# A change to a kernel

A Trainium2 kernel in Tile. Each change is traced through the code before it is run; then its result is given, and at the end why.

## The inputs

From the reference program:

~~~python
D_MODEL = 1024
BATCH = 1
SEQ = 1024
DEPTH = 1
HEAD = 64
D_MIX = D_MODEL
NORM_EPS = 1e-6
RW_WIDTH = D_MIX // 4
RW_HEADS = RW_WIDTH // HEAD
RW_W_RANK = 64
RW_A_RANK = 64
RW_G_RANK = 128
RW_DECAY_SCALE = math.exp(-0.5)
RW_LN_EPS = 64e-5
RW_SIZES = (RW_WIDTH, RW_WIDTH, RW_WIDTH, RW_W_RANK, RW_A_RANK, RW_G_RANK)
RW_PROJ = sum(RW_SIZES)
LRU_WIDTH = D_MIX // 2
LRU_BLOCKS = LRU_WIDTH // HEAD
LRU_CONV = 4
LRU_C = 8.0
LRU_SIZES = (LRU_WIDTH, LRU_WIDTH)
LRU_PROJ = sum(LRU_SIZES)
GLA_WIDTH = D_MIX - RW_WIDTH - LRU_WIDTH
GLA_HEADS = 4
GLA_DV = GLA_WIDTH // GLA_HEADS
GLA_DK = GLA_DV // 2
GLA_KEY_WIDTH = GLA_HEADS * GLA_DK
GLA_GATE_RANK = 16
GLA_GATE_NORM = 16.0
GLA_CHUNK = 64
GLA_SIZES = (GLA_KEY_WIDTH, GLA_KEY_WIDTH, GLA_WIDTH, GLA_GATE_RANK, GLA_WIDTH)
GLA_PROJ = sum(GLA_SIZES)
P_IN = RW_PROJ + LRU_PROJ + GLA_PROJ
D_FF = ((8 * D_MODEL + 3 * 256 - 1) // (3 * 256)) * 256
kernel_name = "hybrid_rwkv7_rglru_gla_block"
~~~

The reference program's inputs, by name, type and shape:

~~~text
x: float32 [1, 1024, 1024]
norm1_g: float32 [1, 1024]
w_in: float32 [1, 1024, 2832]
rw_mu: float32 [1, 1024]
rw_w0: float32 [1, 256]
rw_w_up: float32 [1, 64, 256]
rw_a0: float32 [1, 256]
rw_a_up: float32 [1, 64, 256]
rw_g_up: float32 [1, 128, 256]
rw_k_k: float32 [1, 256]
rw_k_a: float32 [1, 256]
rw_r_k: float32 [1, 4, 64]
rw_ln_g: float32 [1, 256]
rw_ln_b: float32 [1, 256]
lru_conv_w: float32 [1, 4, 512]
lru_conv_b: float32 [1, 512]
lru_wa: float32 [1, 8, 64, 64]
lru_ba: float32 [1, 512]
lru_wx: float32 [1, 8, 64, 64]
lru_bx: float32 [1, 512]
lru_lam: float32 [1, 512]
lru_norm_g: float32 [1, 512]
gla_gk_up: float32 [1, 16, 128]
gla_gk_b: float32 [1, 128]
gla_norm_g: float32 [1, 64]
w_out: float32 [1, 1024, 1024]
norm2_g: float32 [1, 1024]
ffn_w_gate: float32 [1, 1024, 2816]
ffn_w_up: float32 [1, 1024, 2816]
ffn_w_down: float32 [1, 2816, 1024]
final_norm_g: float32 [1024]
~~~

## The kernel

This version passes the check below. Parts that the changes do not touch are left out, as marked.

~~~python
import math
from contextlib import ExitStack
import numpy as np
import concourse.bacc as bacc
import concourse.bass as bass
import concourse.tile as tile
from concourse import mybir
from concourse.bass_utils import run_bass_kernel_spmd
F32 = mybir.dt.float32
F32R = mybir.dt.float32r
AF = mybir.ActivationFunctionType
ALU = mybir.AluOpType
PSUM = bass.MemoryType.PSUM
DRAM = bass.MemoryType.DRAM
P = 128
D = 1024
T = 1024
HT = 512
NK = D // P
DFF = 2816
NF = DFF // P
NIN = 22
KO = (2, 3, 4, 5, 0, 1, 6, 7)
S_DEC = math.exp(-0.5)
VEC_SIZES = (
    ("g1", 8), ("g2", 8), ("gf", 8), ("mu", 8),
    ("w0", 2), ("a0", 2), ("kk", 2), ("ka", 2), ("rk", 2), ("lng", 2), ("lnb", 2),
    ("cw", 16), ("cb", 4), ("ba", 4), ("bx", 4), ("lam", 4), ("lg", 4),
    ("gkb", 1), ("gg", 1),
    ("eps6", 1), ("epsln", 1), ("b0", 1), ("b1", 1), ("hm", 2),
)
VEC = {}
_o = 0
for _n, _s in VEC_SIZES:
    VEC[_n] = _o
    _o += _s
NV = _o
CST_SIZES = (
    ("ident", 128), ("tri2", 128), ("causal", 128), ("mk1", 32), ("mk2", 32),
    ("rs64", 256), ("ones", 128), ("blk", 128), ("cent", 128),
)
CST = {}
_o = 0
for _n, _s in CST_SIZES:
    CST[_n] = (_o, _o + _s)
    _o += _s
NC = _o
ORDER = (
    "R0 H0 a0 l00 b0 k0 l01 a1 L00 c0 l02 X1 P0 b1 p0 "
    "G0 l03 S1 L01 R1 a2 F0 c1 b2 p1 l10 H1 a3 l11 "
    "l13 P1 c2 b3 p2 L10 c3 l12 O0 p3 G1 L11 F1"
).split()
AHEAD = {
    "a0": 5060, "b0": 3000, "a1": 2000, "L00": 1000, "c0": 2250, "b1": 2750, "p0": 100, "G0": 1300,
    "L01": 300, "a2": 1000, "F0": 1940, "c1": 2000, "b2": 3120, "p1": 1000, "a3": 3000, "c2": 2000,
    "b3": 2000, "p2": 880, "L10": 1000, "c3": 2380, "p3": 690, "G1": 330, "L11": 1000, "F1": -70,
}
def hybrid_block(tc, xT, vec, cst, w_in, w_gk, w_ups, lru_w, gk_up, w_out, w_gu, w_dn, outT):
    nc = tc.nc
    V, G, S, PE = nc.vector, nc.gpsimd, nc.scalar, nc.tensor
    with ExitStack() as ctx:
        cp = ctx.enter_context(tc.tile_pool(name="cp", bufs=1, side="left"))
        wp = ctx.enter_context(tc.tile_pool(name="wp", bufs=3, side="left"))
        pm = ctx.enter_context(tc.tile_pool(name="pm", bufs=2, space=PSUM))
        dr = ctx.enter_context(tc.tile_pool(name="dr", bufs=1, space=DRAM))
        vt = cp.tile([P, NV], F32, name="vt")
        ct = cp.tile([P, NC], F32, name="ct")
        ups = cp.tile([P, 512], F32, name="ups")
        gku = cp.tile([32, P], F32, name="gku")
        wgh = cp.tile([P, 8, 32], F32R, name="wgh")
        cdec = cp.tile([P, 4], F32, name="cdec")
        ncdec = cp.tile([P, 4], F32, name="ncdec")
        carry = cp.tile([P, 8], F32, name="carry")
        lhalo = cp.tile([P, 4, 3], F32, name="lhalo")
        lstate = cp.tile([P, 4], F32, name="lstate")
        w0h = cp.tile([P, 4], F32, name="w0h")
        bah = cp.tile([P, 8], F32, name="bah")
        lgh = cp.tile([P, 4], F32, name="lgh")
        cp.tile([P, 24], F32, name="pad_c")
        def vc(n, i=0):
            return vt[:, VEC[n] + i : VEC[n] + i + 1]
        def cc(n):
            return ct[:, CST[n][0] : CST[n][1]]
        ones, blk, cent = cc("ones"), cc("blk"), cc("cent")
        x1d = dr.tile([2, NK, P, HT], F32, name="x1d")
        def split(hi, lo, src, lo_eng):
            S.copy(out=hi, in_=src)
            lo_eng.tensor_tensor(out=lo, in0=src, in1=hi.bitcast(F32), op=ALU.subtract)
        parts = dr.tile([NIN + NK, 2, 2, P, 4, P], F32, name="parts")
        made = set()
        def load_w(src, mt, u, pool=None):
            hi, lo = ((pool or wp).tile([P, 4, P], F32R, name=("v" if pool else "w") + x) for x in "hl")
            with tc.high_priority(offset=500):
# ... lines 94 to 96 left out
                else:
                    made.add((mt, u))
                    raw = wp.tile([P, 4, P], F32, name="wr")
# ... lines 100 to 104 left out
        def mm3(ps, w, mt, xh, xl, pre=(), us=(0, 1), pools=(None, None)):
            src = w[mt - (NIN if mt >= NIN else 0)]
            for u in us:
                hi, lo = pre[u] if u < len(pre) else load_w(src[:, 4 * u : 4 * u + 4], mt, u, pools[u])
                for kk in range(4):
                    k = 4 * u + kk
                    for ww, xx, first, last in ((hi, xh, k == 0, False), (hi, xl, False, False), (lo, xh, False, k == NK - 1)):
                        PE.matmul(out=ps, lhsT=ww[:, kk], rhs=xx(k), start=first, stop=last)
        def rsqrt_exp(out, ps, scale, eps):
            S.activation(out=out, in_=ps, func=AF.Ln, bias=eps, scale=scale)
            S.activation(out=out, in_=out, func=AF.Exp, scale=-0.5)
        yp_ = ExitStack()
        yp = yp_.enter_context(tc.tile_pool(name="yp", bufs=1, side="left"))
        xp_ = ExitStack()
        xp = xp_.enter_context(tc.tile_pool(name="xp", bufs=1, side="left"))
        rp = ExitStack()
        rw = rp.enter_context(tc.tile_pool(name="rw", bufs=1, side="right"))
        rt = rp.enter_context(tc.tile_pool(name="rt", bufs=5, side="right"))
        gl = rp.enter_context(tc.tile_pool(name="gl", bufs=1, side="right"))
        sp_ = ExitStack()
        ps_ = sp_.enter_context(tc.tile_pool(name="ps", bufs=1, space=PSUM))
        def unit(i, shape=(HT,), dt=F32):
            return gl.tile([P, *shape], dt, name=f"u_{i}")
        def prep_ps():
            return ps_.tile([P, HT], F32, name="pi", bufs=2)
        def post_ps():
            return ps_.tile([P, HT], F32, name="pp", bufs=1)
        def mix_ps():
            return ps_.tile([P, HT], F32, name="px", bufs=2)
        def rtt(shape=(2, 256), dt=F32):
            return rt.tile([P, *shape], dt, name="rt", bufs=3)
        def rti(shape=(2, 256), dt=F32):
            return rt.tile([P, *shape], dt, name="ri", bufs=3)
        def rto(shape=(HT,), dt=F32):
            return rt.tile([P, *shape], dt, name="ro", bufs=3)
        def head_sum(src, mat, psf):
            ps = psf()
            PE.matmul(out=ps, lhsT=mat, rhs=src, start=True, stop=True)
            return ps
# ... lines 144 to 157 left out
        def lru_rates():
# ... lines 159 to 175 left out
            V.tensor_scalar(out=ncdec, in0=acc, scalar1=-4.0, scalar2=None, op0=ALU.mult)
        def load_x(h, ks=range(NK)):
            x = ys[h]
            for k in ks:
                nc.sync.dma_start(out=x[:, k, 3:], in_=xT[k, :, h * HT : (h + 1) * HT])
        def split_x(h):
# ... lines 182 to 184 left out
            def square(k):
                sq = rtt((HT,)) if k else acc
                S.activation(out=sq, in_=xk[k], func=AF.Square)
                if k:
                    V.tensor_tensor(out=acc, in0=acc, in1=sq, op=ALU.add)
            for k, x in enumerate(xk):
                a = xp.tile([P, HT], F32R, name=f"xh{k}")
                b = xp.tile([P, HT], F32R, name=f"xl{k}")
# ... lines 193 to 198 left out
            rstd = xp.tile([P, HT], F32, name="rstd")
            def fin():
                ps = head_sum(acc, ones, prep_ps if h else mix_ps)
                rsqrt_exp(rstd, ps, 1.0 / D, vc("eps6"))
            fin()
            return xh, xl, rstd
        def proj(xs, mt, dst):
            xh, xl, rstd = xs
            ps = prep_ps() if mt in (6, 2) and xs[2] is rstd0 else pm.tile([P, HT], F32, name="mm")
            mm3(ps, w_in, mt, lambda k: xh[k], lambda k: xl[k], pre.pop(0) if pre else ())
            with tc.high_priority(offset=500):
                V.tensor_tensor(out=dst, in0=ps, in1=rstd, op=ALU.mult)
        def rw_proj(h, xs):
            pr, pk, pv = (rw.tile([P, 2, HT + 1], F32, name=q) for q in ("pr", "pk", "pv"))
            pw = rw.tile([P, HT + 1], F32, name="pw")
            rw_tiles(xs, {6: pw, 2: pk[:, 0], 3: pk[:, 1], 0: pr[:, 0], 1: pr[:, 1], 4: pv[:, 0], 5: pv[:, 1]})
            return pr, pk, pv, pw
        def rw_proj_g(xs):
            pgl = rw.tile([P, HT + 1], F32, name="pgl")
            rw_tiles(xs, {7: pgl})
            return pgl
        def rw_tiles(xs, dests):
            for mt, t in dests.items():
                proj(xs, mt, t[:, 1:])
                rw_shift(mt, t)
        def rw_shift(mt, t):
            with tc.high_priority(offset=1500):
                S.copy(out=t[:, 0:1], in_=carry[:, mt : mt + 1])
                d = rw.tile([P, HT], F32, name="rd")
                V.tensor_tensor(out=d, in0=t[:, 0:HT], in1=t[:, 1:], op=ALU.subtract)
                S.copy(out=carry[:, mt : mt + 1], in_=t[:, HT : HT + 1])
                V.scalar_tensor_tensor(out=t[:, 1:], in0=d, scalar=vc("mu", mt), in1=t[:, 1:], op0=ALU.mult, op1=ALU.add)
                if mt == 6:
                    S.activation(out=t[0:64, 1:], in_=t[0:64, 1:], func=AF.Tanh)
                if mt == 7:
                    S.activation(out=t[:, 1:], in_=t[:, 1:], func=AF.Tanh, scale=0.5)
                    V.tensor_scalar(out=t[:, 1:], in0=t[:, 1:], scalar1=0.5, scalar2=0.5, op0=ALU.mult, op1=ALU.add)
        hs = lambda hh: slice(64 * hh, 64 * hh + 64)
# ... lines 237 to 240 left out
        def rw_prep(g, pp, y):
# ... lines 242 to 244 left out
            AR = rw.tile([P, 2, 4, 2, 64], F32, name="AR", bufs=2)
            BK = rw.tile([P, 2, 4, 3, 64], F32, name="BK")
            PC = rw.tile([P, 2, 4], F32, name="PC", bufs=2)
            UV = [rw.tile([P, 2, 4, 64], F32, name=f"UV{hh}", bufs=2) for hh in range(2)]
# ... lines 249 to 304 left out
        def rw_inner(pp):
# ... lines 306 to 309 left out
            XL = rw.tile([P, 8, 64], F32, name="XL")
            XK = rw.tile([P, 8, 64], F32, name="XK")
            XR = [rw.tile([P, 8, 64], F32, name=f"XR{hh}", bufs=2) for hh in range(2)]
# ... lines 313 to 323 left out
            BKt = rw.tile([P, 2, 8, 64], F32, name="BKt", bufs=2)
# ... lines 325 to 331 left out
            LP = rti((2, 16, 16))
            Lb, prod = LP[:, 0], LP[:, 1]
            V.tensor_scalar(out=Lb, in0=st[:, :, 0], scalar1=vc("b0"), scalar2=None, op0=ALU.mult)
            V.scalar_tensor_tensor(out=Lb, in0=st[:, :, 1], scalar=vc("b1"), in1=Lb, op0=ALU.mult, op1=ALU.add)
# ... lines 336 to 348 left out
            Tt = rw.tile([P, 8, 64], F32, name="Tt", bufs=2)
            for src, dst in ((Tx, Tm), (Ty, Tt)):
                V.transpose(out=dst.rearrange("p n (b m) -> p m b n", b=4), in_=src.rearrange("p a b c -> p (a b c)"))
            def diag_mm(lhs, rhs, w=32):
                ps = prep_ps()[:, 0 : 8 * w]
                for n in range(8):
                    for hh in range(2):
                        PE.matmul(out=ps[hs(hh), n * w : n * w + w], lhsT=lhs(hh, n), rhs=rhs(hh, n), start=True, stop=True)
                return ps.rearrange("p (n i) -> p n i", i=w)
# ... lines 358 to 372 left out
            MV = rw.tile([P, 8, 64], F32, name="MV")
            S.copy(out=MV, in_=diag_mm(lambda hh, n: XK[ops(hh), n], lambda hh, n: UVn[hh][ops(hh), n], 64))
            return XR, BKt, Tt, MV
        def rw_chain(pp, qq):
# ... lines 377 to 379 left out
            pc = ps_.tile([P, 4, 2, 64], F32, name="pc", bufs=1)
            Ss = []
            py = post_ps().rearrange("p (a c i) -> p a c i", a=2, c=4)
            for c in range(4):
                S0 = state["rw"]
                Ss.append(S0)
                SP = rw.tile([P, 2, 64], F32, name="SP")
                V.tensor_tensor(out=SP, in0=S0, in1=PC[:, :, c].unsqueeze(2).to_broadcast([P, 2, 64]), op=ALU.mult)
                for hp in range(2):
                    for hh in range(2):
                        PE.matmul(out=pc[hs(hh), 0, hp], lhsT=AR[hs(hh), hp, c, 0], rhs=S0[hs(hh), hp], start=True, stop=True)
                R0 = rw.tile([P, 2, 64], F32, name="R0")
                V.tensor_tensor(out=R0, in0=pc[:, 0], in1=MV.rearrange("p (a c) i -> p a c i", a=2)[:, :, c], op=ALU.add)
                for hp in range(2):
                    for hh in range(2):
                        PE.matmul(out=pc[hs(hh), 1, hp], lhsT=Tt[hs(hh), hp * 4 + c], rhs=R0[hs(hh), hp], start=True, stop=True)
                V.tensor_copy(out=UV[0][0:64, :, c], in_=pc[0:64, 1])
                V.tensor_copy(out=UV[1][64:128, :, c], in_=pc[64:128, 1])
                for hp in range(2):
                    for hh in range(2):
                        PE.matmul(out=pc[hs(hh), 2, hp], lhsT=BKt[:, hh, hp * 4 + c], rhs=UV[hh][:, hp, c], start=True, stop=True)
                Sn = rw.tile([P, 2, 64], F32, name="rwS", bufs=3)
                for hp in range(2):
                    V.scalar_tensor_tensor(out=Sn[:, hp], in0=pc[:, 2, hp], scalar=PC[:, hp, c : c + 1], in1=SP[:, hp], op0=ALU.mult, op1=ALU.add)
                state["rw"] = Sn
                if c % 2:
                    for c_ in (c - 1, c):
                        for hp in range(2):
                            for hh in range(2):
                                PE.matmul(out=py[hs(hh), hp, c_], lhsT=UV[hh][:, hp, c_], rhs=XR[hh][:, hp * 4 + c_], start=c_ + hp == 0, stop=False, skip_group_check=True)
                    for c_ in (c - 1, c):
                        for hp in range(2):
                            for hh in range(2):
                                PE.matmul(out=py[hs(hh), hp, c_], lhsT=Ss[c_][hs(hh), hp], rhs=AR[hs(hh), hp, c_, 1], start=False, stop=c_ + hp == 4, skip_group_check=True)
            S.copy(out=ysb, in_=py)
            return ysb.rearrange("p a c i -> p (a c i)")
        def rw_post(g, pp, pgl, ysb, y):
            AR, BK, PC, UV, bonus = pp
            o = 256 * g
            yc = ysb
            sq = rto()
            S.activation(out=sq, in_=yc, func=AF.Square)
            pvv = head_sum(sq, blk, post_ps)
            rsqrt_exp(sq, pvv, 1.0 / 64, vc("epsln"))
            V.tensor_tensor(out=yc, in0=yc, in1=sq, op=ALU.mult)
            for hp in range(2):
                q = slice(hp * 256, hp * 256 + 256)
                V.tensor_scalar(out=yc[:, q], in0=yc[:, q], scalar1=vc("lng", hp), scalar2=vc("lnb", hp), op0=ALU.mult, op1=ALU.add)
            V.tensor_tensor(out=yc.rearrange("p (a b) -> p a b", a=2), in0=yc.rearrange("p (a b) -> p a b", a=2), in1=bonus, op=ALU.add)
            pgt = post_ps()
            for hp in range(2):
                PE.matmul(out=pgt[:, hp * 256 : hp * 256 + 256], lhsT=ups[:, 256 + hp * P : 256 + hp * P + P], rhs=pgl[:, 1 + o : 257 + o], start=True, stop=True)
            V.tensor_tensor(out=y[:, 0:2, 3 + o : 3 + o + 256], in0=pgt.rearrange("p (a b) -> p a b", a=2), in1=yc.rearrange("p (a b) -> p a b", a=2), op=ALU.mult)
        def rw_group(g, pp, pgl, y):
            a = rw_prep(g, pp)
            b = rw_inner(a)
            ysb = rw_chain(a, b)
            rw_post(g, a, pgl(), ysb, y)
        def gla_proj(xs, y):
            xh, xl, rstd = xs
            qk = unit("qk", (2, HT))
            q, k, v, g, gk = qk[:, 0], qk[:, 1], [unit("v0"), unit("v1")], [y[:, 6, 3:], y[:, 7, 3:]], sc[0:32].rearrange("p a b -> p (a b)")
            ps = pm.tile([P, HT], F32, name="mm")
            for kk in range(NK):
                PE.matmul(out=ps[0:32], lhsT=wgh[:, kk], rhs=xh[kk], start=kk == 0, stop=False)
                PE.matmul(out=ps[0:32], lhsT=wgh[:, kk], rhs=xl[kk], start=False, stop=kk == NK - 1)
            V.tensor_tensor(out=gk, in0=ps[0:32], in1=rstd[0:32], op=ALU.mult)
            proj(xs, 16, q)
            proj(xs, 17, k)
# ... lines 449 to 453 left out
        def gla_mix(pp, y):
            q, k, v, gk, g = pp
            ps = mix_ps()
            PE.matmul(out=ps, lhsT=gku, rhs=gk, start=True, stop=True)
            z, e = unit(0), unit(1)
            S.activation(out=z, in_=ps, func=AF.Identity, bias=vc("gkb"))
            V.scalar_tensor_tensor(out=e, in0=z, scalar=-1.0, in1=z, op0=ALU.mult, op1=ALU.min)
            S.activation(out=e, in_=e, func=AF.Exp)
            S.activation(out=e, in_=e, func=AF.Ln, bias=1.0)
            V.scalar_tensor_tensor(out=z, in0=z, scalar=0.0, in1=e, op0=ALU.min, op1=ALU.subtract)
            cs = e
            for i in range(4):
                V.tensor_tensor_scan(out=cs[:, i * P : i * P + P], data0=ones, data1=z[:, i * P : i * P + P], initial=0.0, op0=ALU.mult, op1=ALU.add)
            csv = cs.rearrange("p (c i) -> p c i", i=P)
            em, el, et = (gl.tile([P, 4], F32, name=n) for n in ("em", "el", "et"))
            S.activation(out=em, in_=csv[:, :, 63], func=AF.Exp, scale=1.0 / 16)
            zv = z.rearrange("p (c i) -> p c i", i=P)
            V.tensor_tensor(out=zv, in0=csv, in1=csv[:, :, 63:64].to_broadcast([P, 4, P]), op=ALU.subtract)
            S.activation(out=el, in_=zv[:, :, 127], func=AF.Exp, scale=1.0 / 16)
            V.tensor_tensor(out=et, in0=em, in1=el, op=ALU.mult)
            E1, E2 = unit(2), unit(3)
            S.activation(out=E1, in_=z, func=AF.Exp, scale=1.0 / 16)
            S.activation(out=E2, in_=z, func=AF.Exp, scale=-1.0 / 16)
            V.scalar_tensor_tensor(out=q, in0=q, scalar=32.0 ** -0.5, in1=E1, op0=ALU.mult, op1=ALU.mult)
            V.tensor_tensor(out=k, in0=k, in1=E2, op=ALU.mult)
            hm = vt[:, VEC["hm"] : VEC["hm"] + 2].unsqueeze(2).to_broadcast([P, 2, P])
            for c in range(4):
                cl = slice(c * P, c * P + P)
                c0, c1 = slice(c * P, c * P + 64), slice(c * P + 64, c * P + P)
                pt = mix_ps()
                PE.transpose(out=pt[:, 0:P], in_=k[:, cl], identity=ident)
                for i in range(2):
                    PE.transpose(out=pt[:, P + i * P : 2 * P + i * P], in_=v[i][:, cl], identity=ident)
                tok = unit(2 + c % 2, (3 * P,))
                S.copy(out=tok, in_=pt[:, 0 : 3 * P])
                qb = unit(c % 2, (2, P))
                V.tensor_tensor(out=qb, in0=q[:, cl].unsqueeze(1).to_broadcast([P, 2, P]), in1=hm, op=ALU.mult)
                psc = [mix_ps().rearrange("p (h i) -> p h i", i=P), mix_ps().rearrange("p (h i) -> p h i", i=P)]
                for r in range(2):
                    PE.matmul(out=psc[r][0:64, 0:2], lhsT=k[hs(r), c0], rhs=qb[hs(r)], start=True, stop=True)
                    PE.matmul(out=psc[1 - r][64:128, 0:2, 64:128], lhsT=k[hs(1 - r), c1], rhs=qb[hs(1 - r), :, 64:128], start=True, stop=True)
                for r in range(2):
                    V.tensor_tensor(out=sc[0:64, 2 * r : 2 * r + 2], in0=psc[r][0:64, 0:2], in1=cc("causal")[0:64].unsqueeze(1).to_broadcast([64, 2, P]), op=ALU.mult)
                    V.tensor_tensor(out=sc[64:128, 2 * r : 2 * r + 2, 64:128], in0=psc[r][64:128, 0:2, 64:128],
                                    in1=cc("causal")[64:128, 64:128].unsqueeze(1).to_broadcast([64, 2, 64]), op=ALU.mult)
                S0 = state["gl"]
                Sm = gl.tile([P, 64], F32, name="Sm", bufs=2)
                Sd = gl.tile([P, 64], F32, name="Sd", bufs=2)
                V.tensor_scalar(out=Sm, in0=S0, scalar1=em[:, c : c + 1], scalar2=None, op0=ALU.mult)
                V.tensor_scalar(out=Sd, in0=S0, scalar1=et[:, c : c + 1], scalar2=None, op0=ALU.mult)
                po = mix_ps()
                for e_ in range(2):
                    oc = slice(P * e_, P * e_ + P)
                    for r in range(2):
                        hd = 2 * r + e_
                        PE.matmul(out=po[hs(r), oc], lhsT=tok[:, P + 64 * hd : P + 64 * hd + 64], rhs=sc[:, hd], start=True, stop=False)
                    for r in range(2):
                        PE.matmul(out=po[hs(r), oc], lhsT=Sm[hs(r)], rhs=qb[hs(r), e_], start=False, stop=True)
                for e_ in range(2):
                    S.copy(out=v[e_][:, cl], in_=po[:, P * e_ : P * e_ + P])
                pkv = mix_ps()
                for hd in range(4):
                    r = slice(32 * hd, 32 * hd + 32)
                    PE.matmul(out=pkv[r, 0:64], lhsT=tok[:, 32 * hd : 32 * hd + 32], rhs=tok[:, P + 64 * hd : P + 64 * hd + 64], start=True, stop=True, tile_position=(0, 32 * hd))
                Sn = gl.tile([P, 64], F32, name="glS", bufs=2)
                V.scalar_tensor_tensor(out=Sn, in0=pkv[:, 0:64], scalar=el[:, c : c + 1], in1=Sd, op0=ALU.mult, op1=ALU.add)
                state["gl"] = Sn
            for i in range(2):
                t = unit(1 + 2 * i)
                S.activation(out=t, in_=g[i], func=AF.Tanh, scale=0.5)
                V.tensor_scalar(out=t, in0=t, scalar1=0.5, scalar2=0.5, op0=ALU.mult, op1=ALU.add)
                V.tensor_tensor(out=g[i], in0=g[i], in1=t, op=ALU.mult)
            r = unit("qk", (2, HT))
            for i in range(2):
                sq = unit(2 * i)
                if i:
                    V.tensor_tensor(out=sq, in0=v[i], in1=v[i], op=ALU.mult)
                else:
                    S.activation(out=sq, in_=v[i], func=AF.Square)
                ps = head_sum(sq, blk, mix_ps)
                S.activation(out=r[:, i], in_=ps, func=AF.Ln, bias=vc("eps6"), scale=1.0 / 64)
                V.scalar_tensor_tensor(out=g[i], in0=v[i], scalar=vc("gg"), in1=g[i], op0=ALU.mult, op1=ALU.mult)
            S.activation(out=r, in_=r, func=AF.Exp, scale=-0.5)
            for i in range(2):
                V.tensor_tensor(out=g[i], in0=g[i], in1=r[:, i], op=ALU.mult)
        def lru_proj(i, xs, y):
            xb, gate = y[:, 2 + i], gl.tile([P, HT], F32, name="ga", bufs=2)
            proj(xs, 8 + i, xb[:, 3:])
            proj(xs, 12 + i, gate)
            S.copy(out=xb[:, 0:3], in_=lhalo[:, i])
            S.copy(out=lhalo[:, i], in_=xb[:, HT : HT + 3])
            return xb, gate
        def plus1(out, a, b):
            V.scalar_tensor_tensor(out=out, in0=a, scalar=1.0, in1=b, op0=ALU.add, op1=ALU.mult)
        def lru_mix(p, pp, y):
            it = [(j, 2 * p + j, xb, gate) for j, (xb, gate) in enumerate(pp)]
            out = lambda i: y[:, 2 + i, 3:]
            xc, ig, tt = [], [], []
            for j, i, xb, gate in it:
                ge = unit(2 + j)
                S.activation(out=ge, in_=gate, func=AF.Square, scale=math.sqrt(0.044715))
                plus1(ge, ge, gate)
                S.activation(out=ge, in_=ge, func=AF.Tanh, scale=math.sqrt(2.0 / math.pi))
                plus1(gate, ge, gate)
            for j, i, xb, gate in it:
                lw = gl.tile([P, 2, P], F32, name="lw", bufs=2)
                nc.sync.dma_start(out=lw, in_=lru_w[:, i])
                c = unit(j)
                cw = lambda n: vc("cw", 4 * n + i)
                S.activation(out=c, in_=xb[:, 0:HT], func=AF.Identity, bias=vc("cb", i), scale=cw(0))
                for n in range(1, 4):
                    V.scalar_tensor_tensor(out=c, in0=xb[:, n : n + HT], scalar=cw(n), in1=c, op0=ALU.mult, op1=ALU.add)
                g = unit(2 + j)
                for w, t, b in ((0, out(i), 0), (1, g, 4)):
                    ps = mix_ps()
# ... lines 569 to 573 left out
            for j, i, xb, gate in it:
                t = unit(4 * (1 - j))
                S.activation(out=t, in_=out(i), func=AF.Tanh, scale=cdec[:, i : i + 1], bias=cdec[:, i : i + 1])
                tt.append(t)
            for j, i, xb, gate in it:
                S.activation(out=out(i), in_=out(i), func=AF.Exp, scale=ncdec[:, i : i + 1], bias=ncdec[:, i : i + 1])
                sq = unit(1)
                S.activation(out=sq, in_=out(i), func=AF.Square)
                V.scalar_tensor_tensor(out=tt[j], in0=sq, scalar=1.0, in1=tt[j], op0=ALU.add, op1=ALU.mult)
            for j, i, xb, gate in it:
                S.activation(out=tt[j], in_=tt[j], func=AF.Sqrt, scale=0.25)
# ... lines 585 to 587 left out
                V.tensor_tensor(out=out(i), in0=tt[j], in1=gate, op=ALU.mult)
                sq = unit(2 + j)
                S.activation(out=sq, in_=out(i), func=AF.Square)
                ps = head_sum(sq, blk, mix_ps)
                V.tensor_scalar(out=gate, in0=ps, scalar1=1.0 / 256, scalar2=1e-6, op0=ALU.mult, op1=ALU.add)
        def lru_fin(pp, y):
            for xb, gate in pp:
                S.activation(out=gate, in_=gate, func=AF.Ln)
            for xb, gate in pp:
                S.activation(out=gate, in_=gate, func=AF.Exp, scale=-0.5)
            for i, (xb, gate) in enumerate(pp):
                o = y[:, 2 + i, 3:]
                V.scalar_tensor_tensor(out=o, in0=o, scalar=lgh[:, i : i + 1], in1=gate, op0=ALU.mult, op1=ALU.mult)
        def out_proj(h, y, dst, tmp, ahead=(), fw=None):
            yh, yl = {}, {}
            yh1 = yp.tile([P, NK * (HT + 3)], F32R, name="y0")[:, : NK * HT].rearrange("p (k n) -> p k n", k=NK) if h else None
            with tc.high_priority(offset=500):
                for k in KO:
                    a = yh1[:, k] if h else xp.tile([P, HT], F32R, name=f"xh{k}")
                    b = xp.tile([P, HT], F32R, name=f"xl{k}")
                    split(a, b, y[:, k, 3:], V)
                    yh[k], yl[k] = a, b
            xh, xl = lambda k: yh[KO[k]], lambda k: yl[KO[k]]
            part = []
            for m, alloc in enumerate(ahead):
                part.append(alloc())
                mm3(part[m], w_out, NIN + m, xh, xl, us=(0,))
            for m in range(NK):
                ps = part[m] if m < len(part) else pm.tile([P, HT], F32, name="mm")
                xr = tmp()
                with tc.high_priority(offset=500):
                    nc.sync.dma_start(out=xr, in_=xT[m, :, h * HT : (h + 1) * HT])
                mm3(ps, w_out, NIN + m, xh, xl, us=(1,) if m < len(part) else (0, 1), pools=((fw if h and m == 7 else None), (fw if h and m >= 6 else None)))
                with tc.high_priority(offset=500):
                    dst(m, ps, xr)
        def spill(m, ps, xr):
            V.tensor_tensor(out=xr, in0=ps, in1=xr, op=ALU.add)
            nc.sync.dma_start(out=x1d[0, m], in_=xr)
        ys = [yp.tile([P, NK, HT + 3], F32, name=f"y{h}") for h in range(2)]
        yp.tile([P, 16], F32, name="pad_y")
        with tc.high_priority(offset=20000):
            wz = rw.tile([P, HT], F32, name="rd")
            V.memset(wz, 0.0)
            wps = post_ps()
            for _ in range(2):
                PE.matmul(out=wps, lhsT=wz[:, 0:P], rhs=wz, start=True, stop=True)
        with tc.high_priority(offset=10000):
            S.dma_start(out=vt, in_=vec)
            pre = [[load_w(w_in[6, :, 0:4], 6, 0)]]
            load_x(0, range(2))
            with tc.high_priority(offset=-500):
                pre.append([load_w(w_in[2, :, 0:4], 2, 0)])
            load_x(0, range(2, 4))
            with tc.high_priority(offset=-500):
                pre[0].append(load_w(w_in[6, :, 4:8], 6, 1))
            load_x(0, range(4, NK))
            nc.sync.dma_start(out=ct[:, CST["ones"][0] :], in_=cst[:, CST["ones"][0] :])
            xs = split_x(0)
        rstd0 = xs[2]
        rwS = rw.tile([P, 2, 64], F32, name="rwS", bufs=3)
        V.memset(rwS, 0.0)
        glS = gl.tile([P, 64], F32, name="glS", bufs=2)
        V.memset(glS, 0.0)
        sc = gl.tile([P, 4, P], F32, name="sc")
# ... lines 652 to 655 left out
        def flow(t, fn, *a):
            with tc.high_priority(offset=AHEAD[t]):
                return fn(*a)
        E = {"xs0": xs}
        def step(t):
            h = int(t[1]) if t[0] not in "abcp" else int(t[1]) // 2
            y, xs = ys[h], E.get(f"xs{h}")
            k = t[0]
# ... lines 664 to 691 left out
            elif k == "O":
                out_proj(0, y, spill, lambda: rtt((HT,)))
            elif k == "F":
                flow(t, lru_fin, [E[f"l{h}{j}"] for j in range(4)], y)
# ... lines 696 to 698 left out
        fx = ctx.enter_context(tc.tile_pool(name="fx", bufs=1, side="right"))
        ft = ctx.enter_context(tc.tile_pool(name="ft", bufs=7, side="right"))
        x1 = fx.tile([P, NK, T], F32, name="x1")
        N1, N2 = slice(0, HT), slice(HT, T)
        H2 = NK // 2
        def tmp(dt=F32):
            return ft.tile([P, HT], dt, name="ft")
        SLOT = {}
        XC = {}
        def slot(pool, key, dt=F32R):
            SLOT.setdefault(key, pool)
            return pool.tile([P, HT], dt, name=f"q_{key}")
        def combo(pool, c, k, src, eng):
            hi, lo = (slot(pool, f"{c}{x}{k}") for x in "hl")
            split(hi, lo, src, eng)
            XC.setdefault(c, []).append((hi, lo))
        def sumsq(acc, src, first, eng):
            if first:
                S.activation(out=acc, in_=src, func=AF.Square)
            else:
                sq = tmp()[:, : src.shape[1]]
                S.activation(out=sq, in_=src, func=AF.Square)
                eng.tensor_tensor(out=acc, in0=acc, in1=sq, op=ALU.add)
        def norm2(js, psum):
            acc = tmp()
            for k in range(NK):
                sumsq(acc, x1[:, k, js], k == 0, V)
            def fin():
                ps = psum()
                PE.matmul(out=ps, lhsT=ones, rhs=acc, start=True, stop=True)
                rs = tmp()
                rsqrt_exp(rs, ps, 1.0 / D, vc("eps6"))
                return rs
            return fin
        def normed(k, js, rs):
            xk = x1[:, k, js]
            V.scalar_tensor_tensor(out=xk, in0=xk, scalar=vc("g2", k), in1=rs, op0=ALU.mult, op1=ALU.mult)
            return xk
        for k in range(NK):
            nc.sync.dma_start(out=x1[:, k, N1], in_=x1d[0, k])
        fin0 = norm2(N1, post_ps)
        def first_half():
            rs = fin0()
            for k in range(H2):
                combo(fx, "b11", k, normed(k, N1, rs), V)
            for k in range(H2):
                combo(fx, "b21", k, normed(k + H2, N1, rs), V)
        fw = ctx.enter_context(tc.tile_pool(name="fw", bufs=3, side="right"))
        turn = {"r": 0, "w": 0}
        def raw_w(src, own=None):
            turn["r"] += 1
            a = turn["r"] % 5 < 3 if own is None else not own
            raw = wp.tile([P, 4, P], F32, name="wr") if a else fw.tile([P, 4, P], F32, name="wr2", bufs=2)
            nc.sync.dma_start(out=raw, in_=src)
            return raw
        def split_w(src, eng=G, own=None):
            turn["w"] += 1
            pool, n = (wp, "w") if (turn["w"] % 2 if own is None else not own) else (fw, "v")
            hi, lo = (pool.tile([P, 4, P], F32R, name=n + x) for x in "hl")
            split(hi, lo, src, eng)
            return hi, lo
        def sub(out, a, b, eng, op=ALU.subtract):
            eng.tensor_tensor(out=out, in0=a, in1=b, op=op)
            return out
        def product(ps, w, xc, first):
            hi, lo = w
            for kk, (xh, xl) in enumerate(xc):
                for i, (ww, xx) in enumerate(((hi, xh), (hi, xl), (lo, xh))):
                    PE.matmul(out=ps, lhsT=ww[:, kk], rhs=xx, start=first and kk + i == 0, stop=kk == len(xc) - 1 and i == 2, skip_group_check=True)
        KF = NF // 2
        hd = dr.tile([NF, 2, P, HT], F32, name="hd")
        wd = dr.tile([4, KF, P, HT], F32, name="wd")
        td = dr.tile([4, KF, P, HT], F32, name="td")
        GU = {}
        def prep_gate(f, keep_raw=False, eng=G):
            with tc.high_priority(offset=500):
                a11 = raw_w(w_gu[0, f, :, 0:4])
                w1 = split_w(a11, eng)
                a12 = raw_w(w_gu[0, f, :, 4:8])
                w2 = split_w(a12, eng)
            GU[f] = {"raw": (a11, a12) if keep_raw else None, "w": [w1, w2]}
        fe_ = ExitStack()
        fe = fe_.enter_context(tc.tile_pool(name="fe", bufs=3, side="right"))
        def prep_early(f, h):
            hi, lo = ((fe if f > 1 else fw).tile([P, 4, P], F32R, name="v" + x) for x in "hl")
            split(hi, lo, raw_w(w_gu[0, f, :, 4 * h : 4 * h + 4]), V)
            GU.setdefault(f, {"raw": None, "w": []})["w"].append((hi, lo))
        PRE = 4
        AHEAD_OUT = 6
        def keep(m, ps, xr):
            if m == 3:
                first_half()
            if m == AHEAD_OUT - 1:
                sp_.close()
                E["pf"] = ctx.enter_context(tc.tile_pool(name="pf", bufs=6, space=PSUM))
            if m in (4, 5, 6):
                with tc.high_priority(offset=-20):
                    prep_early(*((2, 0), (2, 1), (3, 0))[m - 4])
            V.tensor_tensor(out=x1[:, m, N2], in0=ps, in1=xr, op=ALU.add)
            nc.sync.dma_start(out=x1d[1, m], in_=x1[:, m, N2])
        bank = lambda: pm.tile([P, HT], F32, name="mm")
        out_proj(1, ys[1], keep, tmp, [bank, bank, prep_ps, prep_ps, mix_ps, mix_ps], fw)
        fx.tile([P, 24], F32, name="pad_f")
        pf = E["pf"]
        bank2 = lambda: pf.tile([P, HT], F32, name="mm2")
        with tc.high_priority(offset=100):
            for f, h in ((0, 0), (0, 1), (1, 0)):
                prep_early(f, h)
        fin1 = norm2(N2, bank2)
        xp_.close()
        yp_.close()
        fy = ctx.enter_context(tc.tile_pool(name="fy", bufs=1, side="left"))
        def gate_p1(f):
            g = GU[f]
            g["a"] = bank2()
            product(g["a"], g["w"][0], XC["b11"], True)
            g["t1"] = tmp()
            S.copy(out=g["t1"], in_=g["a"])
        def gate_p2(f):
            g = GU[f]
            b = bank()
            product(b, g["w"][1], XC["b21"], True)
            V.tensor_tensor(out=g["t1"], in0=b, in1=g["t1"], op=ALU.add)
            S.activation(out=g["t1"], in_=g["t1"], func=AF.Silu)
        def gate_up(f, nxt):
            g = GU.pop(f)
            with tc.high_priority(offset=500):
                a21 = raw_w(w_gu[1, f, :, 0:4])
                a22 = raw_w(w_gu[1, f, :, 4:8])
                s1 = sub(fw.tile([P, 4, P], F32, name="ws"), a21, a22, V, ALU.add)
                w5 = split_w(s1)
                a11, a12 = g["raw"] or (raw_w(w_gu[0, f, :, 0:4]), raw_w(w_gu[0, f, :, 4:8]))
                s2 = sub(fw.tile([P, 4, P], F32, name="ws"), s1, a11, V)
# ... lines 832 to 834 left out
            with tc.high_priority(offset=500):
                w7 = split_w(sub(a21, a11, a21, V))
            product(g["a"], w6, XC["t2"], False)
            t2 = tmp()
            S.copy(out=t2, in_=g["a"])
# ... lines 840 to 842 left out
            with tc.high_priority(offset=500):
                w4 = split_w(a22)
            product(g["a"], w7, XC["t3"], False)
            t3 = tmp()
            S.copy(out=t3, in_=g["a"])
# ... lines 848 to 850 left out
            with tc.high_priority(offset=500):
                w3 = split_w(sub(s2, a12, s2, V))
            product(g["a"], w4, XC["t4"], False)
            V.tensor_tensor(out=g["t1"], in0=g["a"], in1=g["t1"], op=ALU.mult)
            nc.sync.dma_start(out=hd[f, 0], in_=g["t1"])
            product(c, w3, XC["b22"], False)
            V.tensor_tensor(out=t2, in0=c, in1=t2, op=ALU.add)
            S.activation(out=t2, in_=t2, func=AF.Silu)
            V.tensor_tensor(out=t2, in0=t2, in1=t3, op=ALU.mult)
            nc.sync.dma_start(out=hd[f, 1], in_=t2)
            return g["t1"], t2
        def room(k):
            return [x1[:, 4 * (k % 2) + i, N2] for i in range(4)]
        def dn_rows(m0, k):
            return w_dn[k, :, m0 : m0 + 4].rearrange("p m c -> p (m c)")
        def weight_sums(k):
            with tc.high_priority(offset=100):
                a21, a22, a11, a12 = r = room(k)
                for t, src in zip(r, (dn_rows(4, k), dn_rows(4, KF + k), dn_rows(0, k), dn_rows(0, KF + k))):
                    nc.sync.dma_start(out=t, in_=src)
            for i, o, a, b, op in ((0, a22, a21, a22, ALU.add), (2, a21, a11, a21, ALU.subtract), (1, a11, a22, a11, ALU.subtract), (3, a12, a12, a11, ALU.subtract)):
                sub(o, a, b, V, op)
                nc.sync.dma_start(out=wd[i, k], in_=o)
        def hidden_room(k):
            with tc.high_priority(offset=100):
                r = room(k)
                for h in range(2):
                    nc.sync.dma_start(out=r[h], in_=hd[k, h])
            return r
        def hidden_sums(k, r, b21, b22):
            b11, b12, t2, t4 = r
            for i, o, a, b in ((0, b11, b12, b11), (2, b12, b22, b12), (1, t2, b22, b11), (3, t4, b21, t2)):
                sub(o, a, b, V)
                nc.sync.dma_start(out=td[i, k], in_=o)
        def gate_p5(f):
            g = GU[f]
            with tc.high_priority(offset=500):
                a21 = raw_w(w_gu[1, f, :, 0:4])
                a22 = raw_w(w_gu[1, f, :, 4:8])
                s = tmp().rearrange("p (m c) -> p m c", c=P) if f == 3 else fw.tile([P, 4, P], F32, name="ws")
                g["s"] = sub(s, a21, a22, V, ALU.add)
                w = split_w(g["s"], V)
            g["c"] = (bank if f < 2 else bank2)()
            product(g["c"], w, XC["t1"], True)
        def gate_p6(f):
            g = GU[f]
            with tc.high_priority(offset=500):
                w = split_w(sub(g["s"], g["s"], raw_w(w_gu[0, f, :, 0:4]), V), V)
            product(g["a"], w, XC["t2"], False)
            g["t2"] = x1[:, f, N1]
            S.copy(out=g["t2"], in_=g["a"])
        def gate_p7(f):
            g = GU[f]
            with tc.high_priority(offset=500):
                a21 = raw_w(w_gu[1, f, :, 0:4])
                w = split_w(sub(a21, raw_w(w_gu[0, f, :, 0:4]), a21, V), V)
            product(g["a"], w, XC["t3"], False)
            g["t3"] = x1[:, f, N2]
            S.copy(out=g["t3"], in_=g["a"])
            V.tensor_tensor(out=g["t3"], in0=g["c"], in1=g["t3"], op=ALU.add)
# ... lines 911 to 925 left out
        rs = fin1()
# ... lines 927 to 936 left out
        fz = ctx.enter_context(tc.tile_pool(name="fz", bufs=1, side="right"))
# ... lines 938 to 974 left out
        use = {"n": 0}
        def load_t(src, key=None):
            if key is None:
                key = ring[use["n"] % len(ring)]
                use["n"] += 1
            t = slot(SLOT[key], key, F32)
            nc.sync.dma_start(out=t, in_=src)
            return t
        def dn(m0, k):
            return raw_w(w_dn[k, :, m0 : m0 + 4])
        def ws(i, k):
            return raw_w(wd[i, k].rearrange("p (m c) -> p m c", c=P))
        for k in range(NK):
            nc.sync.dma_start(out=x1[:, k, N2], in_=x1d[1, k])
        def down(out, first, wsrc, tsrc, extra=lambda k: None, js=slice(0, HT), own_w=False, open_=lambda m: True):
            for k in range(KF):
                with tc.high_priority(offset=500):
                    t = tsrc(k)
                    hi, lo = wsrc(k) if own_w else split_w(wsrc(k), V)
                    th, tl = (tmp(F32R)[:, : js.stop - js.start] for _ in range(2))
                    split(th, tl, t[:, js], V)
                    extra(k)
                for m in range(4):
                    for i, (ww, xx) in enumerate(((hi, th), (hi, tl), (lo, th))):
                        PE.matmul(out=out(m), lhsT=ww[:, m], rhs=xx, start=first and open_(m) and k + i == 0, stop=k == KF - 1 and i == 2, skip_group_check=True)
        def add_x1(out, m0, js):
            with tc.high_priority(offset=600):
                for m in range(4):
                    xm = x1[:, m0 + m, js]
                    V.tensor_tensor(out=xm, in0=out(m), in1=xm, op=ALU.add)
        def square(acc, js, m, eng):
            xm = x1[:, m, js]
            if m == 0:
                S.activation(out=acc, in_=xm, func=AF.Square)
            else:
                sq = tmp()[:, : js.stop - js.start]
                S.activation(out=sq, in_=xm, func=AF.Square)
                eng.tensor_tensor(out=acc, in0=acc, in1=sq, op=ALU.add)
        def rstd(js, acc):
            n = js.stop - js.start
            ps = bank2()
# ... lines 1016 to 1025 left out
        def spread(dg):
            ps = bank2()[:, : dg.shape[1]]
            PE.matmul(out=ps, lhsT=ones, rhs=dg, start=True, stop=True)
            return ps
        def emit(js, r, ks):
            for k in ks:
                V.scalar_tensor_tensor(out=x1[:, k, js], in0=x1[:, k, js], scalar=vc("gf", k), in1=r, op0=ALU.mult, op1=ALU.mult)
                nc.sync.dma_start(out=outT[k, :, js], in_=x1[:, k, js])
        A = [bank2() for _ in range(4)]
        B = [bank(), bank(), bank2(), bank2()]
# ... lines 1036 to 1046 left out
        Q1, Q2 = slice(0, HT // 2), slice(HT // 2, HT)
        add_x1(lambda m: A[m][:, Q2], 4, Q2)
        acc2, acc1 = tmp(), tmp()
        def sq2(k):
            if k >= 3:
                square(acc2, N2, k - 3, V)
        B = [bank(), bank(), bank2(), bank2()]
        b = B.__getitem__
        down(b, True, lambda k: dn(0, KF + k), lambda k: load_t(hd[KF + k, 0]), sq2)
        add_x1(b, 0, N1)
        W = {}
        wkeys, tkeys = kept[: 2 * KF], kept[2 * KF : 3 * KF]
        T4 = {}
        def t4(k):
            T4[k] = load_t(td[3, k], tkeys[k])
            return T4[k]
        def w21(k):
            hi, lo = (slot(SLOT[q], q).rearrange("p (m c) -> p m c", c=P) for q in wkeys[2 * k : 2 * k + 2])
            split(hi, lo, dn(4, KF + k), V)
            W[k] = hi, lo
            return hi, lo
        st = {}
        def in1(k):
            if k == 1:
                st["d"] = rstd(N2, acc2)
            if k == 3:
                st["r"] = spread(st["d"])
            if 4 <= k <= 7:
                emit(N2, st["r"], (2 * k - 8, 2 * k - 7))
            if k >= 7:
                square(acc1, N1, k - 7, V)
        down(lambda m: A[m][:, Q1], False, w21, t4, in1, Q1, True)
        add_x1(lambda m: A[m][:, Q1], 4, Q1)
        C = [bank(), bank()]
        def in2(k):
            if k in (0, 1):
                for m in (4 + 2 * k, 5 + 2 * k):
                    square(acc1[:, Q1], Q1, m, V)
            if k == 3:
                st["d"] = rstd(Q1, acc1[:, Q1])
            if k == 5:
                st["r"] = spread(st["d"])
            if 6 <= k <= 9:
                emit(Q1, st["r"], (2 * k - 12, 2 * k - 11))
        down(lambda m: C[m // 2][:, m % 2 * 256 : m % 2 * 256 + 256], True, lambda k: W[k], lambda k: T4[k], in2, Q2, True, lambda m: m % 2 == 0)
        for m in range(4):
            S.activation(out=x1[:, m, Q2], in_=x1[:, m, Q2], func=AF.Copy, scale=vc("gf", m))
        for i in range(2):
            xm = x1[:, 4 + 2 * i : 6 + 2 * i, Q2]
            V.tensor_tensor(out=xm, in0=C[i].rearrange("p (m n) -> p m n", m=2), in1=xm, op=ALU.add)
            for m in (4 + 2 * i, 5 + 2 * i):
                square(acc1[:, Q2], Q2, m, V)
        for m in range(4, NK):
            S.activation(out=x1[:, m, Q2], in_=x1[:, m, Q2], func=AF.Copy, scale=vc("gf", m))
        r = spread(rstd(Q2, acc1[:, Q2]))
        rs4 = tmp()[:, : HT // 2]
        S.copy(out=rs4, in_=r)
        for k in range(NK):
            if k >= 6:
                G.tensor_tensor(out=x1[:, k, Q2], in0=x1[:, k, Q2], in1=rs4, op=ALU.mult)
            else:
                V.tensor_tensor(out=x1[:, k, Q2], in0=x1[:, k, Q2], in1=r, op=ALU.mult)
        for i, k in enumerate((0, 2, 6, 4)):
            (nc.sync, S)[i % 2].dma_start(out=outT[k : k + 2, :, Q2].rearrange("k p n -> p k n"), in_=x1[:, k : k + 2, Q2])
def _constants():
    c = np.zeros((P, NC), np.float32)
    def put(n, a):
        c[:, CST[n][0] : CST[n][1]] = a
    p = np.arange(P)
    j64 = p % 64
    i64 = np.arange(64)
    same = (p[:, None] // 64 == p[None, :] // 64).astype(np.float32)
    put("ident", np.eye(P))
    put("blk", same)
    put("ones", 1.0)
    put("cent", np.eye(P) - same / 64.0)
    put("tri2", np.concatenate([j64[:, None] < i64[None], j64[:, None] <= i64[None]], 1))
    put("causal", p[:, None] <= p[None, :])
    r, q = j64[:, None], i64[None]
    put("mk1", ((r // 32 == q // 32) & (r % 32 >= 16))[:, i64 % 32 < 16])
    put("mk2", np.repeat(r >= 32, 32, 1))
    put("rs64", (np.arange(256) % 64 != 0)[None])
    return c
def _lay(i):
    f = lambda n: np.asarray(i[n])[0]
    v = np.zeros((P, NV), np.float32)
    def put(n, a):
        a = np.asarray(a)
        w = a.size // P
        v[:, VEC[n] : VEC[n] + w] = a.reshape(w, P).T
    put("g1", f("norm1_g"))
    put("g2", f("norm2_g"))
    put("gf", i["final_norm_g"])
    put("mu", f("rw_mu"))
    for n, k in (("w0", "rw_w0"), ("a0", "rw_a0"), ("kk", "rw_k_k"), ("ka", "rw_k_a"), ("rk", "rw_r_k"), ("lng", "rw_ln_g"), ("lnb", "rw_ln_b"),
                 ("cw", "lru_conv_w"), ("cb", "lru_conv_b"), ("ba", "lru_ba"), ("bx", "lru_bx"), ("lam", "lru_lam"), ("lg", "lru_norm_g"), ("gkb", "gla_gk_b")):
        put(n, f(k))
    put("gg", np.tile(f("gla_norm_g"), 2))
    v[:, VEC["eps6"]] = 1e-6
    v[:, VEC["epsln"]] = 64e-5
    bp, b4 = np.arange(P) // 32 % 2, np.arange(P) // 8 % 4
    v[:, VEC["hm"] : VEC["hm"] + 2] = np.arange(P)[:, None] // 32 % 2 == np.arange(2)[None]
    v[:, VEC["b0"]] = b4 == 2 * bp
    v[:, VEC["b1"]] = b4 == 2 * bp + 1
    w_in = f("w_in")
    swap = lambda w, ax: np.take(w, np.r_[0:64, 128:192, 64:128, 192:256], axis=ax)
    cols = np.concatenate([w_in[:, : 2048 + 512], swap(w_in[:, 2048 + 528 :], 1)], 1)
    tiled = lambda w: np.ascontiguousarray(w.reshape(w.shape[0] // P, P, w.shape[1] // P, P).transpose(2, 1, 0, 3))
    lw = np.zeros((P, 4, 2, P), np.float32)
    for b in range(8):
        s = slice(64 * (b % 2), 64 * (b % 2) + 64)
        lw[s, b // 2, 0, s] = f("lru_wa")[b]
        lw[s, b // 2, 1, s] = f("lru_wx")[b]
    return (
        np.ascontiguousarray(np.asarray(i["x"])[0].T).reshape(NK, P, T),
        v,
        _constants(),
        tiled(cols),
        np.ascontiguousarray(w_in[:, 2560:2576].reshape(8, P, 16).transpose(1, 0, 2)),
        np.concatenate([np.concatenate([f("rw_w_up"), f("rw_a_up")], 0), f("rw_g_up")], 1),
        lw,
        np.concatenate([f("gla_gk_up")] * 2, 0),
        tiled(np.concatenate([f("w_out")[:768], swap(f("w_out")[768:], 0)], 0))[:, :, KO],
        np.stack([tiled(f("ffn_w_gate")), tiled(f("ffn_w_up"))]),
        np.ascontiguousarray(f("ffn_w_down").reshape(NF, P, NK, P)),
    )
_INS = ("xT", "vec", "cst", "w_in", "w_gk", "w_ups", "lru_w", "gk_up", "w_out", "w_gu", "w_dn")
def kernel(**inputs):
    arrays = _lay(inputs)
    nc = bacc.Bacc("TRN2", target_bir_lowering=False, num_devices=1)
    aps = [nc.dram_tensor(n + "_dram", a.shape, mybir.dt.from_np(a.dtype), kind="ExternalInput").ap() for n, a in zip(_INS, arrays)]
    out = nc.dram_tensor("out_0_dram", (NK, P, T), F32, kind="ExternalOutput").ap()
    with tile.TileContext(nc, schedule_with_timeline_sim=True) as tc:
        hybrid_block(tc, *aps, out)
    r = run_bass_kernel_spmd(nc, [{n + "_dram": a for n, a in zip(_INS, arrays)}], core_ids=[0])
    o = np.asarray(r.results[0]["out_0_dram"])
    return np.ascontiguousarray(o.reshape(D, T).T)[None]
~~~

## The check

Each version is built for the chip and then run in the instruction-level simulator with its race detector on. The run must end, and the outputs must be finite and agree with the reference within bounds. A version can fail by a data race, a semaphore race, a deadlock, NaN or inf, wrong values, a read of memory that it has not written, or a refusal by the build. The simulator fills memory that was never written with NaN and refuses most reads of bytes that still belong to an earlier tile. Tile gives a tile its slot at its first write; tiles of one tag take their slots in the order in which the code first writes them, while other ready work may be reordered; a deadlock over slots is found when the kernel is built. The race detector takes semaphore waits and drains, with what follows from them, as order. Queue order serves between TensorE's matmuls and transposes, except in the row-tile case below; on another engine it does not order a compute instruction's write after an earlier compute instruction's read, whatever the distance. It also counts as data races, when nothing orders them, two engines on one PSUM bank and 32-partition quadrant, reads included; two matmuls from different row tiles of one tiling mode into one bank and quadrant; and two Pool instructions in which different Q7 cores both read or both write the same 16 partitions, the cores being counted from each operand's start partition. A wait on an engine's compute instruction covers its earlier compute instructions. Most reads of SBUF or PSUM bytes last written under another tensor's name are refused, padding included.

## Change 1, to the kernel above

~~~diff
--- before.py
+++ after.py
@@ -27,7 +27,7 @@
     ("w0", 2), ("a0", 2), ("kk", 2), ("ka", 2), ("rk", 2), ("lng", 2), ("lnb", 2),
     ("cw", 16), ("cb", 4), ("ba", 4), ("bx", 4), ("lam", 4), ("lg", 4),
     ("gkb", 1), ("gg", 1),
-    ("eps6", 1), ("epsln", 1), ("b0", 1), ("b1", 1), ("hm", 2),
+    ("eps6", 1), ("epsln", 1), ("b0", 1), ("b1", 1),
 )
 VEC = {}
 _o = 0
@@ -476,7 +476,7 @@
             S.activation(out=E2, in_=z, func=AF.Exp, scale=-1.0 / 16)
             V.scalar_tensor_tensor(out=q, in0=q, scalar=32.0 ** -0.5, in1=E1, op0=ALU.mult, op1=ALU.mult)
             V.tensor_tensor(out=k, in0=k, in1=E2, op=ALU.mult)
-            hm = vt[:, VEC["hm"] : VEC["hm"] + 2].unsqueeze(2).to_broadcast([P, 2, P])
+            h32 = lambda hd: slice(32 * hd, 32 * hd + 32)
             for c in range(4):
                 cl = slice(c * P, c * P + P)
                 c0, c1 = slice(c * P, c * P + 64), slice(c * P + 64, c * P + P)
@@ -486,12 +486,13 @@
                     PE.transpose(out=pt[:, P + i * P : 2 * P + i * P], in_=v[i][:, cl], identity=ident)
                 tok = unit(2 + c % 2, (3 * P,))
                 S.copy(out=tok, in_=pt[:, 0 : 3 * P])
-                qb = unit(c % 2, (2, P))
-                V.tensor_tensor(out=qb, in0=q[:, cl].unsqueeze(1).to_broadcast([P, 2, P]), in1=hm, op=ALU.mult)
                 psc = [mix_ps().rearrange("p (h i) -> p h i", i=P), mix_ps().rearrange("p (h i) -> p h i", i=P)]
-                for r in range(2):
-                    PE.matmul(out=psc[r][0:64, 0:2], lhsT=k[hs(r), c0], rhs=qb[hs(r)], start=True, stop=True)
-                    PE.matmul(out=psc[1 - r][64:128, 0:2, 64:128], lhsT=k[hs(1 - r), c1], rhs=qb[hs(1 - r), :, 64:128], start=True, stop=True)
+                for hd in (0, 2, 1, 3):
+                    r, e_ = hd // 2, hd % 2
+                    PE.matmul(out=psc[r][0:64, e_], lhsT=k[h32(hd), c0], rhs=q[h32(hd), cl], start=True, stop=True, tile_position=(32 * hd, 0))
+                for hd in (0, 2, 1, 3):
+                    r, e_ = hd // 2, hd % 2
+                    PE.matmul(out=psc[r][64:128, e_, 64:128], lhsT=k[h32(hd), c1], rhs=q[h32(hd), c1], start=True, stop=True, tile_position=(32 * hd, 64))
                 for r in range(2):
                     V.tensor_tensor(out=sc[0:64, 2 * r : 2 * r + 2], in0=psc[r][0:64, 0:2], in1=cc("causal")[0:64].unsqueeze(1).to_broadcast([64, 2, P]), op=ALU.mult)
                     V.tensor_tensor(out=sc[64:128, 2 * r : 2 * r + 2, 64:128], in0=psc[r][64:128, 0:2, 64:128],
@@ -508,7 +509,7 @@
                         hd = 2 * r + e_
                         PE.matmul(out=po[hs(r), oc], lhsT=tok[:, P + 64 * hd : P + 64 * hd + 64], rhs=sc[:, hd], start=True, stop=False)
                     for r in range(2):
-                        PE.matmul(out=po[hs(r), oc], lhsT=Sm[hs(r)], rhs=qb[hs(r), e_], start=False, stop=True)
+                        PE.matmul(out=po[hs(r), oc], lhsT=Sm[h32(2 * r + e_)], rhs=q[h32(2 * r + e_), cl], start=False, stop=True, tile_position=(64 * r + 32 * e_, 64 * r))
                 for e_ in range(2):
                     S.copy(out=v[e_][:, cl], in_=po[:, P * e_ : P * e_ + P])
                 pkv = mix_ps()
@@ -1145,7 +1146,6 @@
     v[:, VEC["eps6"]] = 1e-6
     v[:, VEC["epsln"]] = 64e-5
     bp, b4 = np.arange(P) // 32 % 2, np.arange(P) // 8 % 4
-    v[:, VEC["hm"] : VEC["hm"] + 2] = np.arange(P)[:, None] // 32 % 2 == np.arange(2)[None]
     v[:, VEC["b0"]] = b4 == 2 * bp
     v[:, VEC["b1"]] = b4 == 2 * bp + 1
     w_in = f("w_in")
~~~

### Trace

1. The diff, hunk by hunk.
- Hunk 1 drops `("hm", 2)` from `VEC_SIZES`; `NV` shrinks by 2, and so does `vt`.
- Hunk 2 replaces the `hm` view with `h32`, a slice of 32 partitions.
- Hunk 3 removes `qb` (tags `u_0`, `u_1`) and its VectorE multiply. The four K=64 score matmuls become eight K=32 matmuls into `psc[0]`, `psc[1]` (tag `px`, bufs=2), with `tile_position=(32 * hd, 0)` and `(32 * hd, 64)`.
- Hunk 4 makes the state matmul into `po` K=32, reading `Sm[h32(..)]` and `q[h32(..), cl]`, at `(64 * r + 32 * e_, 64 * r)`.
- Hunk 5 drops the host fill of `hm`.

2. Does removing `hm` move another vector? It is the last entry, so every other `VEC` offset stays. No printed line still names `"hm"`. SBUF use only falls.

3. Is the arithmetic the same? The old mask was `p // 32 % 2 == e_`, so `qb[hs(r), e_]` kept only partitions 64r+32e_ to 64r+32e_+31, which is head `hd = 2 * r + e_`. The new matmul contracts over exactly `h32(hd)`. For hd=3: r=1, e_=1, partitions 96:128, output `psc[1][0:64, 1]`. The evacuation `sc[0:64, 2 * r : 2 * r + 2]` from `psc[1][0:64, 0:2]` puts it in `sc[:, 3]`, as `rhs=sc[:, hd]` expects. The second loop pairs keys `c1` with queries `c1` into `psc[r][64:128, e_, 64:128]`, the region the second evacuation reads. For `po`, `Sm[h32(2r+e_)]` is [32, 64] and `q` is [32, 128], giving [64, 128] in `po[hs(r), oc]`. The sums match the old ones.

4. Are the operands and positions legal? The Trainium skill, "TensorE: Matmul & The Clock Gate", says the tile's row must equal the start partition of `lhsT` and `rhs`, and its column the start partition of the output, at 0, 32, 64 or 96. Score loops: operands start at 32·hd, outputs at 0 and 64. `po`: operands start at 64r+32e_, output at 64r. All agree. Whether the builder takes a 32×64 tile at row 96 is not settled by the printed lines.

5. Who writes the newly read bytes? `q` is `qk[:, 0]`, written by `proj(xs, 16, q)` and scaled in place before the loop; `Sm` is written whole by `V.tensor_scalar(out=Sm, ...)`. Tile orders TensorE after both. `r = unit("qk", (2, HT))` takes the slot only after the tile's last reader, now a matmul of c=3; that matmul needs nothing from `r`, so no cycle forms. Removing `qb` removes eight... in count, four writes alternating on `u_0` and `u_1`, and with them the waits for those slots and the wait of the score matmuls on that VectorE multiply.

6. Which banks and row tiles do the score matmuls use? `mix_ps()` gives [P, 512] fp32, 2 KiB per partition, one bank. First loop, any chunk:
- hd=0: bank A (`psc[0]`), partitions 0:64, columns 0:128, row tile 0.
- hd=2: bank B (`psc[1]`), partitions 0:64, columns 0:128, row tile 64.
- hd=1: bank A, partitions 0:64, columns 128:256, row tile 32.
- hd=3: bank B, partitions 0:64, columns 128:256, row tile 96.

Second loop: the same four on partitions 64:128, columns 64:128 and 192:256. All eight have K=32 and M=64, one tiling mode.

7. How did the old code stand? `psc[r]` was written only with `lhsT=k[hs(r), ..]` (and `psc[1 - r]` with `hs(1 - r)`), so bank A saw row tile 0 alone and bank B row tile 64 alone. The mask `hm` was what let both heads of a bank share a row tile.

8. Do hd=0 and hd=1 now collide? Both write bank A, quadrants 0 and 1, from row tiles 0 and 32. The Trainium skill, "PSUM — Partial Sum Buffer", says different row tiles may not access one bank at the same time, that software must synchronise them, and that disjoint columns of a bank and quadrant still collide. The check counts this pair as a data race and does not accept queue order across row tiles.

9. Does anything order the pair? Tile gives two TensorE instructions on one PSUM tile queue order only; separate PSUM tiles per row tile are left to the author, and here both share `psc[0]`. The hd=2 matmul between them writes another bank and is no wait on hd=0's completion; it may wait for bank B's slot. At c=0 the `px` order is `ps`, `pt`, `psc[0]`, `psc[1]` over two slots, so hd=2 waits for `S.copy(out=tok, in_=pt...)`. That copy follows the transposes, which precede hd=0, so it says nothing of hd=0's completion. The inputs of hd=1, `k` and `q`, come from VectorE instructions that precede both matmuls. No wait or drain stands between them. The same holds for hd=2 against hd=3 and for both pairs of the second loop. The race arises at c=0 of the first `gla_mix` and in every chunk through c=3 of the second.

10. Does `po` repeat it? The new state matmuls: (e_=0, r=0) row 0 and (e_=1, r=0) row 32 both write partitions 0:64 of the one bank; rows 64 and 96 both write 64:128. Between them lie only K=128 matmuls on the same queue, whose inputs `tok` and `sc` were ready earlier. Formerly each half of `po` had one K=64 row tile. This is a second race of the same kind, met later in the chunk.

11. Are the written-bits sound? Score matmuls all carry `start=True, stop=True` and nothing accumulates, so cleared bits do no harm. In `po`, the group for e_=0 ends before the `start=True` of e_=1 clears the bank's bits on those quadrants, as before, and each `start=False` matmul adds onto columns its own group just wrote.

12. Can slots deadlock? The `px` sequence per chunk is unchanged: `pt`, `psc[0]`, `psc[1]`, `po`, `pkv`. `psc[0]` is first written by hd=0 and `psc[1]` by hd=2, in allocation order, and each waits only on readers of an older tile.

13. Lines of `gla_proj`, `step` and the prologue are left out; the finding rests on the printed matmuls.

14. Weighing. Values, written bytes and slots close in steps 3, 5, 11 and 12. The row-tile collision of step 9 is present on every schedule, since no semaphore separates hd=0 from hd=1 in `psc[0]`, and it comes before the one in `po`. A refusal by the build of the new tile positions or of the shared bank is possible and would come first, but no printed line or stated rule forces it. The forecast is a data race on a PSUM bank.

Verdict before the run: it fails with a data race (chance of passing: 7 in 100).

### Result

The version failed with a data race.

~~~text
PsumBankConflict: PSUM bank conflict (core 0): PE WRITE(px_1974) and the earlier PE WRITE(px_1974) both use PSUM bank 4, partitions 0-31, and nothing orders them: the earlier instruction is PE instruction #713 and engine PE is only synchronized with PE instructions through #699. PSUM collision: two Tensor Engine matmuls from different row tiles (stationary operands at SBUF partitions 0 and 32, tiling mode 32x64) write the same PSUM bank quadrant (partitions 0-63 and 0-63) without ordering. The PE array runs different row tiles of one tiling mode concurrently; on trn2 this is NRT error 1004 (PSUM_COLLISION) at 4 or more fp32 columns per matmul and silently wrong sums at 1-2 columns.
Prior Instruction I-1976 :  PE Matmult out=[dt.float32@px_1974_set:[[512, 64], [1, 128]]] in=[dt.float32@u_qk_1438_set:[[1024, 32], [1, 128]], dt.float32@u_qk_1438_set+512:[[1024, 32], [1, 64]]] start_tensor_calc=True stop_tensor_calc=True tile_size=(32, 64) tile_position=(0, 0) 
Current Instruction I-1978 :  PE Matmult out=[dt.float32@px_1974_set+128:[[512, 64], [1, 128]]] in=[dt.float32@u_qk_1438_set+32768:[[1024, 32], [1, 128]], dt.float32@u_qk_1438_set+33280:[[1024, 32], [1, 64]]] start_tensor_calc=True stop_tensor_calc=True tile_size=(32, 64) tile_position=(32, 0) 
~~~

## Trying a fix

Steps 6, 8 and 9 found it: I-1976 is hd=0 and I-1978, at column 128, is hd=1, both in px_1974, bank 4, from rows 0 and 32. PE is synchronized only through #699, not #713. Step 10's `po` repeats it. Each row tile needs its own tile.

~~~diff
--- before.py
+++ after.py
@@ -487,15 +487,10 @@
                 tok = unit(2 + c % 2, (3 * P,))
                 S.copy(out=tok, in_=pt[:, 0 : 3 * P])
-                psc = [mix_ps().rearrange("p (h i) -> p h i", i=P), mix_ps().rearrange("p (h i) -> p h i", i=P)]
                 for hd in (0, 2, 1, 3):
-                    r, e_ = hd // 2, hd % 2
-                    PE.matmul(out=psc[r][0:64, e_], lhsT=k[h32(hd), c0], rhs=q[h32(hd), cl], start=True, stop=True, tile_position=(32 * hd, 0))
-                for hd in (0, 2, 1, 3):
-                    r, e_ = hd // 2, hd % 2
-                    PE.matmul(out=psc[r][64:128, e_, 64:128], lhsT=k[h32(hd), c1], rhs=q[h32(hd), c1], start=True, stop=True, tile_position=(32 * hd, 64))
-                for r in range(2):
-                    V.tensor_tensor(out=sc[0:64, 2 * r : 2 * r + 2], in0=psc[r][0:64, 0:2], in1=cc("causal")[0:64].unsqueeze(1).to_broadcast([64, 2, P]), op=ALU.mult)
-                    V.tensor_tensor(out=sc[64:128, 2 * r : 2 * r + 2, 64:128], in0=psc[r][64:128, 0:2, 64:128],
-                                    in1=cc("causal")[64:128, 64:128].unsqueeze(1).to_broadcast([64, 2, 64]), op=ALU.mult)
+                    psc = mix_ps()
+                    PE.matmul(out=psc[0:64, 0:P], lhsT=k[h32(hd), c0], rhs=q[h32(hd), cl], start=True, stop=True, tile_position=(32 * hd, 0))
+                    PE.matmul(out=psc[64:128, 64:128], lhsT=k[h32(hd), c1], rhs=q[h32(hd), c1], start=True, stop=True, tile_position=(32 * hd, 64))
+                    V.tensor_tensor(out=sc[0:64, hd], in0=psc[0:64, 0:P], in1=cc("causal")[0:64], op=ALU.mult)
+                    V.tensor_tensor(out=sc[64:128, hd, 64:128], in0=psc[64:128, 64:128], in1=cc("causal")[64:128, 64:128], op=ALU.mult)
                 S0 = state["gl"]
                 Sm = gl.tile([P, 64], F32, name="Sm", bufs=2)
@@ -503,7 +498,7 @@
                 V.tensor_scalar(out=Sm, in0=S0, scalar1=em[:, c : c + 1], scalar2=None, op0=ALU.mult)
                 V.tensor_scalar(out=Sd, in0=S0, scalar1=et[:, c : c + 1], scalar2=None, op0=ALU.mult)
-                po = mix_ps()
                 for e_ in range(2):
-                    oc = slice(P * e_, P * e_ + P)
+                    po = mix_ps()
+                    oc = slice(0, P)
                     for r in range(2):
                         hd = 2 * r + e_
@@ -511,6 +506,5 @@
                     for r in range(2):
                         PE.matmul(out=po[hs(r), oc], lhsT=Sm[h32(2 * r + e_)], rhs=q[h32(2 * r + e_), cl], start=False, stop=True, tile_position=(64 * r + 32 * e_, 64 * r))
-                for e_ in range(2):
-                    S.copy(out=v[e_][:, cl], in_=po[:, P * e_ : P * e_ + P])
+                    S.copy(out=v[e_][:, cl], in_=po[:, oc])
                 pkv = mix_ps()
                 for hd in range(4):
~~~

Each score tile now sees one row tile, and each `po` tile sees one per partition half. A reused `px` slot waits for the VectorE or ScalarE readers, which follow the earlier matmuls. Tiles per chunk rise from five to eight, still over two banks, with no reader depending on a later `px` tile. The K=128 to K=32 accumulation changes mode, as the old K=64 one did. Schedule changes could expose a hidden conflict elsewhere. Chance of passing: 86 in 100.

The patched version passed the check.

The run confirms the patch as a whole; the `po` hunk was not tested alone, and the patched version was not run on a chip. It cures the fault. It has a cost: two `px` banks serve four heads, so a later head waits for an evacuation, and mask multiplies rise from four to eight. "Each row tile needs its own tile" is too strong: rows 0 and 64 share the first `po` in different quadrants.

## Why change 1 failed

The rule stands in the message and in the Trainium skill, "PSUM — Partial Sum Buffer": different row tiles of one tiling mode may not write one bank and quadrant without synchronisation. By both, a chip would be harmed: each matmul of the reported pair writes 128 columns, and error 1004 comes at 4 or more (not run on a chip). Before the change, the mask `hm` let both heads of a bank share one row tile.

The trace in hindsight. Steps 8 and 9 decided it. Step 10 is false in "Between them lie only K=128 matmuls": the K=32 matmul (e_=0, r=1), row tile 64, also lies between the row 0 and row 32 matmuls. It adds no wait. Step 10 states the second race as a fact, and the try repeats it ("Step 10's `po` repeats it"), but the first run stopped before it, and whether the K=128 matmuls in between, of another tiling mode, order the pair is not shown. It stays a forecast: the patched version puts the pair in separate `po` tiles, so its pass does not test it. The doubt of steps 4 and 14 is settled: the build accepted the 32x64 tile positions.

To carry over. When a change splits a contraction into matmuls of smaller K with their own `tile_position` rows, list for each PSUM tile the row tiles that write each bank and quadrant. Two row tiles of one tiling mode there need another bank (such as separate PSUM tiles) or quadrant, one shared row tile (as with the mask `hm`), a wait or an explicit drain; disjoint columns, or a matmul of that mode to another bank in between, do not separate them.
